# A change to a kernel

A Trainium2 kernel in raw Bass. Each change is traced through the code before it is run; then its result is given, and at the end why.

## The inputs

From the reference program:

~~~python
D_MODEL = 1024
BATCH = 1
SEQ = 512
DEPTH = 2
N_EVEN = (DEPTH + 1) // 2
N_ODD = DEPTH // 2
D_FF = 2816
MIX_WIDTH = D_MODEL
HALF = MIX_WIDTH // 2
CONV_WIDTH = 4
RG_WIDTH = HALF
RG_BLOCKS = 8
RG_BLK = RG_WIDTH // RG_BLOCKS
RG_C = 8.0
ML_HEADS = 4
ML_DH = HALF // ML_HEADS
ML_CHUNK = 64
ML_NORM_EPS = 1e-6
RK_WIDTH = HALF
RK_HEADS = 8
RK_DH = RK_WIDTH // RK_HEADS
RK_DECAY_LORA = 32
RK_A_LORA = 32
RK_G_LORA = 64
RK_NORM_EPS = 64e-5
GLA_HEADS = 4
GLA_DK = 64
GLA_DV = HALF // GLA_HEADS
GLA_GATE_LORA = 16
GLA_TAU = 16.0
GLA_CHUNK = 64
GLA_NORM_EPS = 1e-5
DEEPNORM_ALPHA = (2.0 * DEPTH) ** 0.25
DEEPNORM_BETA = (8.0 * DEPTH) ** -0.25
LN_EPS = 1e-5
EVEN_SIZES = (RG_WIDTH, RG_WIDTH, 2 * HALF, HALF, HALF, 2 * ML_HEADS)
EVEN_IN = sum(EVEN_SIZES)
RK_SIZES = (RK_WIDTH, RK_WIDTH, RK_WIDTH, RK_DECAY_LORA, RK_A_LORA, RK_G_LORA)
RK_IN = sum(RK_SIZES)
GLA_SIZES = (GLA_HEADS * GLA_DK, GLA_HEADS * GLA_DK, HALF, GLA_GATE_LORA, HALF)
GRID_W = 64
NA_KH = 8
def setup_inputs(seed=0):
    out = dict(first_inputs(seed))
    for name, value in second_inputs(seed + 1).items():
        if name != "x":
            out[name + "_2"] = value
    return out
def setup_inputs(seed=0):
    import zlib
    import numpy as np
    out = dict(_drawn_inputs(seed))
    spreads = {}
    factors = {'mem_norm_g_2': 2.716}
    for name, (base, spread) in spreads.items():
        noise = np.random.default_rng([zlib.crc32(name.encode()), seed]).standard_normal(out[name].shape)
        drawn = base * np.exp(spread * noise) if base else spread * noise
        out[name] = __import__('jax').numpy.asarray(drawn.astype(out[name].dtype))
    for name, factor in factors.items():
        out[name] = (out[name] * factor).astype(out[name].dtype)
    return out
~~~

## The kernel

This version passes the check below. Parts that the changes do not touch are left out, as marked.

~~~python
from contextlib import ExitStack, nullcontext
import numpy as np
import concourse.bass as bass
from concourse import mybir
from dataclasses import dataclass
F32 = mybir.dt.float32
F32R = mybir.dt.float32r
ALU = mybir.AluOpType
ACT = mybir.ActivationFunctionType
AX_X = mybir.AxisListType.X
P = 128
S = 512
D = 1024
KT = D // P
DEPTH = 2
DFF = 2816
FT = DFF // P
# ... lines 18 to 35 left out
    def __init__(self, sem, base=PRIME):
        self.sem, self.base = sem, base
    def at(self, n):
        return self.base + n
# ... lines 40 to 62 left out
    at = 0
# ... lines 64 to 113 left out
    at, out = 0, {}
# ... lines 115 to 123 left out
        at = start[name]
# ... lines 125 to 164 left out
    def wait(self, n=None):
# ... lines 166 to 186 left out
def program(nc, t):
# ... lines 188 to 191 left out
    with ctx:
        def sb(name, shape, dt=F32, scope=ctx):
            return scope.enter_context(nc.sbuf_tensor(name, shape, dt))
# ... lines 195 to 202 left out
        X = sb("X", [P, KT, S])
# ... lines 204 to 206 left out
        stats = sb("stats", [P, 2, S])
# ... lines 208 to 211 left out
        bank = [ctx.enter_context(nc.psum_tensor(f"bank{b}", [P, S], F32)) for b in range(8)]
        const = {name: consts[:, n, :] if n < 2 else mixer_consts[:, n - 2, :] for n, name in enumerate(const_names)}
        def col(name, n=0):
            return cols[:, col_at[name] + n:col_at[name] + n + 1]
# ... lines 216 to 224 left out
        half_psum, half_shifted, half_centred, half_squared, half_part, half_means, half_var, half_rstd = (
# ... lines 226 to 229 left out
        lead_scaled, lead_shifted, var_ready = signal("lead_scaled"), signal("lead_shifted"), signal("var_ready")
# ... lines 231 to 293 left out
        def linear(pe, out, s, at, kts, hi, lo, first=True, last=True, group=True):
            wh, wl = (w_hi[:, s, :], w_lo[:, s, :]) if isinstance(s, int) else s
            for n, k in enumerate(kts):
# ... lines 297 to 299 left out
                mm = pe.matmul(out, wl[:, w], hi(k), start=False, stop=last and n == len(kts) - 1,
                               skip_group_check=not group)
# ... lines 302 to 318 left out
        with stage_block() as block:
            @block.sync
            def _(sp):
# ... lines 322 to 324 left out
                for q in range(4):
                    sp.dma_start(quarter(raw[:, 0, :], q), quarter(t["weights"][0], q)).then_inc(first_raw[q], 16)
                    for k in (2 * q, 2 * q + 1):
                        sp.dma_start(X[:, k, :], t["x"][:, k, :]).then_inc(x_loaded[k], 16)
# ... lines 329 to 348 left out
        norm = [None]
        HS = S // 2
        halves = (slice(0, HS), slice(HS, S))
        def early_hi(act, nb, c, v):
            act.wait_ge(raw_loaded[c % 2], (c // 2 + 1) * 16)
            act.wait_ge(chunk_used.sem, PRIME + nb.gone)
            act.activation(nb.early[v][0], raw[:, c % 2, :], ACT.Copy).then_inc(hi_ready.sem, 1)
        def early_lo(dve, nb, c, v):
            dve.wait_ge(hi_ready.sem, PRIME + c + 1)
            dve.tensor_tensor(nb.early[v][1], raw[:, c % 2, :], nb.early[v][0].bitcast(F32),
                              ALU.subtract).then_inc(lo_ready.sem, 1)
# ... lines 360 to 365 left out
        def lead_vector(dve, n0):
            nb = norm[0]
            def centre(t, k):
                x = X[:, k, halves[t]]
                dve.tensor_tensor(x, x, bank[7 - t][:, 0:HS], ALU.subtract).then_inc(lead_shifted.sem, 1)
            def scale(t, k):
# ... lines 372 to 378 stand in the diff
                for k in range(KT):
                    if k + 1 < KT:
                        centre(t, k + 1)
                    if k == 0:
                        dve.wait_ge(half_rstd[nb.p].sem, half_rstd[nb.p].at(2 * t + 2))
# ... lines 384 to 400 stand in the diff
                    bias = col("ln_b", (nb.layer * 3 + nb.which) * KT + k)
                    act.wait_ge(lead_scaled.sem, lead_scaled.at(q + 1))
                    act.activation(x_hi[:, k, halves[t]], x, ACT.Identity, bias=bias).then_inc(x_ready.sem, 1)
                    act.activation(x, x, ACT.Identity, bias=bias).then_inc(rounded.sem, 1)
                    if t == 0:
                        if k == 0:
                            square_half(act, nb, 1, 0)
                        elif k == 4:
                            square_half(act, nb, 1, 1)
                        elif k == 7:
                            half_square(act, nb, 1)
                            half_scale(act, nb, 1)
            third_hi(act, n0 + 2)
# ... lines 414 to 421 stand in the diff
                                   ALU.subtract).then_inc(split_ready.sem, 1)
        def lead_tensor(pe, n0):
            nb = norm[0]
            pe.wait_ge(lo_ready.sem, PRIME + n0 + 1)
            for t in range(2):
                xt, yt = (lambda k: x_hi[:, k, halves[t]]), (lambda k: x_lo[:, k, halves[t]])
                for k in range(KT):
                    pe.wait_ge(split_ready.sem, split_ready.at(t * KT + k + 1))
                    for v in range(2):
                        mm = linear(pe, bank[v][:, halves[t]], nb.early[0], (v * KT + k) * P, [k], xt, yt, first=k == 0,
# ... lines 432 to 442 left out
        def whole_lead_scalar(act):
            for k in range(KT):
# ... lines 445 to 449 left out
                act.activation(x_hi[:, k, :], X[:, k, :], ACT.Copy).then_inc(rounded.sem, 1)
# ... lines 451 to 482 left out
        SHIFT = 4
        BEFORE = 6
        def shift_tensor(pe, acc, shift=SHIFT):
            if norm[0] is None:
                pe.wait_ge(loads_done, 48)
            pe.wait_ge(zsum_ready.sem, zsum_ready.at(shift - 1))
            pe.matmul(bank[6][:, :], const["mean_d"], acc, start=True, stop=True).then_inc(mean_ready.sem, 1)
        def centre_vector(dve, n, scale, b, before=BEFORE, shift=SHIFT):
            dve.scalar_tensor_tensor(out=X[:, n, :], in0=b[:, :], scalar=scale, in1=X[:, n, :],
# ... lines 492 to 496 left out
            for k in range(before) if n == before - 1 else [n]:
                dve.wait_ge(z_ready.sem, z_ready.at(k + 1))
                dve.scalar_tensor_tensor(out=X[:, k, :], in0=bank[6][:, :], scalar=-float(KT / shift), in1=X[:, k, :],
                                         op0=ALU.mult, op1=ALU.add).then_inc(centred.sem, 1)
        def square_scalar(act, k, accq, sq):
# ... lines 502 to 504 left out
            act.activation(sq[:, k % 2, :] if k else accq, X[:, k, :], ACT.Square).then_inc(square_ready.sem, 1)
        def half_sums(pe, nb, t):
            b = bank[7 - t]
            if t == 0:
                pe.wait_ge(part_ready.sem, part_ready.at(KT - 3))
# ... lines 510 to 518 stand in the diff
            pe.matmul(b[:, 0:HS], const["mean_d"], X[:, KT - 1, halves[t]], start=False, stop=True, skip_group_check=True)
            pe.wait_ge(half_squared[nb.p].sem, half_squared[nb.p].at(2 * t + 2))
            pe.matmul(b[:, HS:S], const["mean_d"], nb.sq[:, 1, halves[t]], start=False, stop=True,
                      skip_group_check=True).then_inc(half_means[nb.p].sem, 1)
        def half_tiles(pe, nb, tiles, hi, lo, first, c=None):
            part = lambda f, t: (lambda k: f(k)[:, halves[t]])
            for v, (s, at, ks) in enumerate(tiles):
                if c is not None:
                    pe.wait_ge(lo_ready.sem, PRIME + c + v + 1)
                linear(pe, bank[nb.banks[v]][:, 0:HS], s, at, ks, part(hi, 0), part(lo, 0), first=first, last=True,
                       group=False).then_inc(half_psum[nb.p].sem, 1)
            half_sums(pe, nb, 0)
            for v, (s, at, ks) in enumerate(tiles):
                pe.wait_ge(half_centred[nb.p].sem, half_centred[nb.p].at(v + 1))
                out, n = bank[nb.banks[v]][:, HS:S], 3
                mm = linear(pe, out, s, at, ks[:n], part(hi, 1), part(lo, 1), first=first, last=False, group=False)
                if v == 0:
                    half_stats(pe, nb, 0)
                mm = linear(pe, out, s, at + n * P, ks[n:], part(hi, 1), part(lo, 1), first=False, last=True, group=False)
                if nb.used[v] is None:
                    mm.then_inc(half_psum[nb.p].sem, 1)
                else:
                    mm.then_inc(chunk_used.sem, 1)
        def half_shift(dve, nb, shift=SHIFT):
            for k in (KT - 2, KT - 1):
                dve.scalar_tensor_tensor(out=X[:, k, :], in0=bank[6][:, :], scalar=-float(KT / shift), in1=X[:, k, :],
                                         op0=ALU.mult, op1=ALU.add).then_inc(half_shifted[nb.p].sem, 1)
        def half_residual(dve, nb, t, v):
            x = X[:, KT - 2 + v, halves[t]]
            if t == 0:
                dve.wait_ge(half_shifted[nb.p].sem, half_shifted[nb.p].at(v + 1))
                dve.wait_ge(half_psum[nb.p].sem, half_psum[nb.p].at(v + 1))
            elif nb.used[v] is None:
                dve.wait_ge(half_psum[nb.p].sem, half_psum[nb.p].at(3))
            else:
                dve.wait_ge(chunk_used.sem, PRIME + nb.used[v] + 1)
            dve.scalar_tensor_tensor(out=x, in0=bank[nb.banks[v]][:, halves[t]], scalar=nb.scale, in1=x,
                                     op0=ALU.mult, op1=ALU.add).then_inc(half_centred[nb.p].sem, 1)
        def half_variance(dve, nb, t):
            var = half_var[nb.p]
            dve.wait_ge(var.sem, var.at(2 * t + 1))
            dve.tensor_tensor(stats[:, 0, halves[t]], bank[7 - t][:, HS:S], stats[:, 1, halves[t]],
                              ALU.subtract).then_inc(var.sem, 1)
        def square_half(act, nb, t, v):
            act.wait_ge(half_centred[nb.p].sem, half_centred[nb.p].at(2 * t + v + 1))
            if t == 0:
                act.wait_ge(square_used.sem, square_used.at(KT - 4 + v))
            act.activation(nb.sq[:, v, halves[t]], X[:, KT - 2 + v, halves[t]], ACT.Square)\
                .then_inc(half_squared[nb.p].sem, 1)
        def half_part_sum(pool, nb, t):
            if t == 0:
                pool.wait_ge(part_ready.sem, part_ready.at(KT - 3))
                pool.wait_ge(square_used.sem, square_used.at(KT - 3))
            pool.wait_ge(half_centred[nb.p].sem, half_centred[nb.p].at(2 * t + 1))
            acc, accq = nb.acc[:, halves[t]], nb.accq[:, halves[t]]
            pool.tensor_tensor(acc, acc, X[:, KT - 2, halves[t]], ALU.add).then_inc(half_part[nb.p].sem, 1)
            pool.wait_ge(half_squared[nb.p].sem, half_squared[nb.p].at(2 * t + 1))
            pool.tensor_tensor(accq, accq, nb.sq[:, 0, halves[t]], ALU.add).then_inc(half_part[nb.p].sem, 1)
# ... lines 577 to 588 stand in the diff
                pool.wait_ge(zsum_ready.sem, zsum_ready.at(k - 1))
                pool.tensor_tensor(acc, acc if k > 1 else X[:, 0, :], X[:, k, :], ALU.add).then_inc(zsum_ready.sem, 1)
            for k in range(1, n):
                pool.wait_ge(centred.sem, centred.at(k + 1))
                pool.wait_ge(part_ready.sem, part_ready.at(k - 1))
                pool.tensor_tensor(acc, acc if k > 1 else X[:, 0, :], X[:, k, :], ALU.add).then_inc(part_ready.sem, 1)
                pool.wait_ge(square_ready.sem, square_ready.at(k + 1))
                pool.wait_ge(square_used.sem, square_used.at(k - 1))
# ... lines 597 to 603 stand in the diff
            n1 = n0 + FT
            c_next[0] = n1 + 2 * KT
            scope = ExitStack()
            with scope:
# ... lines 608 to 612 left out
                acc, accq, sq = prod[:, 0, :], prod[:, 1, :], silu
                hi, lo = x_parts()
                joined = norm[0] is not None
                lead_tiles = 2 * KT if joined else KT
                c6 = n1 + 2 * KT - 4
                nb = Boundary(l, which, 0.5 / ALPHA, (4, 5), (c6 + 2, c6 + 3), acc, accq, sq, 1 - norm[0].p if joined else 0,
                              tuple((wide(g_hi, k), wide(g_lo, k)) for k in (FH, FH + 4)), c6 + 2, True)
                with stage_block(True) as block:
# ... lines 621 to 625 left out
                    def _(pe):
# ... lines 627 to 639 left out
                        def down(i, v, first=False):
                            for u in range(2):
# ... lines 642 to 645 left out
                                linear(pe, bank[4 + v][:, :], s, 0, range(FH * u, FH * u + FH), g_tile(g_hi, first),
                                       g_tile(g_lo, first), first=u == 0, last=u == 1).then_inc(chunk_used.sem, 1)
# ... lines 648 to 669 left out
                    def _(act):
# ... lines 671 to 697 left out
                        for j in range(2 * BEFORE, 2 * KT - 1):
                            split2(j // 2, j % 2)
                            if j == 2 * BEFORE:
# ... lines 701 to 709 stand in the diff
                        def rest(i, u):
                            j = i * 2 + u
                            dve.wait_ge(act_ready.sem, act_ready.at(1) + j)
# ... lines 713 to 736 left out
                            centre_vector(dve, n, 0.5 / ALPHA, bank[4 + n % 2])
                        split2(BEFORE, 0)
                        half_shift(dve, nb)
# ... lines 740 to 747 stand in the diff
                            j = i * 2 + u
                            pool.wait_ge(rounded.sem, rounded.at(lead_tiles + 1) + j)
                            pool.tensor_tensor(g_lo[:, j, :], prod[:, u, :], g_hi[:, j, :].bitcast(F32),
# ... lines 751 to 756 left out
                        sums_pool(pool, acc, accq, sq, KT - 2)
                        half_part_sum(pool, nb, 0)
# ... lines 759 to 761 left out
            norm[0] = nb
        def part_of_output(pe, c0, i, kts, first):
            j, v = divmod(i, 2)
            c = c0 + j
            return linear(pe, bank[i][:, :], c % 2, (v * KT + kts[0]) * P, kts, *x_parts(), first=first, last=not first,
                          group=False)
        def mixer_out(l, begun, rest, ready):
# ... lines 769 to 772 left out
            with scope:
                nm = f"o{stage_no[0]}_"
                sq = sb(nm + "sq", [P, 2, S], F32, scope)
                sums = sb(nm + "sums", [P, 2, S], F32, scope)
                sb(nm + "below", [P, 14 * 256], F32, scope)
                early_his = sb(nm + "early_hi", [P, 2, CHUNK], F32R, scope)
                sb(nm + "between", [P, 28 * 256], F32, scope)
                early_los = sb(nm + "early_lo", [P, 2, CHUNK], F32R, scope)
# ... lines 781 to 784 left out
                with stage_block(True) as block:
# ... lines 786 to 810 left out
                    def _(act):
# ... lines 812 to 815 left out
                        for k in range(KT - 2):
                            square_scalar(act, k, accq, sq)
                            if k in (2, 4):
                                early_hi(act, nb, n0 + n + k // 2 - 1, k // 2 - 1)
                        for v in range(2):
                            square_half(act, nb, 0, v)
                    @block.vector
                    def _(dve):
                        split = ahead(split_lo, dve, n0, n, 1)
                        for j in range(n - 1):
                            if begun - 1 <= j < 2:
                                split(j // 2, j % 2)
                            for v in range(2):
                                if v == 0:
                                    dve.wait_ge(psum_ready.sem, psum_ready.at(j + 1))
                                else:
                                    dve.wait_ge(chunk_used.sem, PRIME + n0 + j + 1)
# ... lines 833 to 846 stand in the diff
                        dve.tensor_tensor(acc[:, halves[0]], acc[:, halves[0]], X[:, KT - 2, halves[0]], ALU.add)\
                            .then_inc(half_part[nb.p].sem, 1)
                        half_residual(dve, nb, 0, 1)
                        early_lo(dve, nb, n0 + n + 1, 1)
                    @block.gpsimd
                    def _(pool):
                        pool.wait_ge(z_ready.sem, z_ready.at(2))
                        pool.tensor_tensor(acc, X[:, 0, :], X[:, 1, :], ALU.add).then_inc(zsum_ready.sem, 1)
                        for k in range(1, KT - 2):
                            pool.wait_ge(square_ready.sem, square_ready.at(k + 1))
                            pool.wait_ge(square_used.sem, square_used.at(k - 1))
                            pool.tensor_tensor(accq, accq, sq[:, k % 2, :], ALU.add).then_inc(square_used.sem, 1)
                        pool.wait_ge(square_used.sem, square_used.at(KT - 3))
                        pool.wait_ge(half_squared[nb.p].sem, half_squared[nb.p].at(1))
                        pool.tensor_tensor(accq[:, halves[0]], accq[:, halves[0]], sq[:, 0, halves[0]], ALU.add)\
                            .then_inc(half_part[nb.p].sem, 1)
            end_stage(psum_ready=n - 1, **{**EARLY, "zsum_ready": 1})
            norm[0] = nb
# ... lines 865 to 871 left out
                def at(kb, *shape, rows=P):
                    n = int(np.prod(shape))
                    ap = arena[0:rows, kb * 256:kb * 256 + n]
                    return ap.rearrange("p (a b) -> p a b", b=shape[-1])
# ... lines 876 to 1106 left out
        def mlstm(at, U, QK, O, VT, fr, ucol):
# ... lines 1108 to 1112 left out
            sq, rs = at(32, 2, S), at(36, 2, S)
# ... lines 1114 to 1286 left out
        def odd_mixer(l):
            n0 = c_next[0]
            c_next[0] = n0 + ODD_TILES // 2
            with ExitStack() as scope:
                arena = sb("odd_arena", [P, 99 * 256], F32, scope)
                def at(kb, *shape, rows=P):
                    n = int(np.prod(shape))
                    ap = arena[0:rows, int(kb * 256):int(kb * 256) + n]
                    return ap if len(shape) == 1 else ap.rearrange("p (a b) -> p a b", b=shape[1])
                RK = at(0, 13, S)
# ... lines 1297 to 1303 left out
        def gla(n0, at, RK, one_less, OG, lora, scan_reset):
# ... lines 1305 to 1323 left out
            with stage_block(True) as block:
# ... lines 1325 to 1487 left out
                def _(dve):
# ... lines 1489 to 1496 left out
                    def shift(j):
                        dve.wait_ge(chunk_used.sem, PRIME + n0 + j + 1)
                        for v in range(2):
# ... lines 1500 to 1505 left out
                            last = dve.scalar_tensor_tensor(
# ... lines 1507 to 1591 left out
        def rwkv_features(n0, at, RK, one_less, KD, BI, BV, GO, last, masks, kappa, lora, reset):
# ... lines 1593 to 1601 left out
            with stage_block() as block:
# ... lines 1603 to 1649 left out
                def _(act):
# ... lines 1651 to 1671 left out
                    for k in range(4):
# ... lines 1673 to 1677 left out
                        act.activation(bonus_in[k], A[:, k, :], ACT.Identity, scale=col("rk_k_a", k),
                                       bias=one_less[:, 13 + k:14 + k]).then_inc(rows_ready.sem, 1)
# ... lines 1680 to 1695 left out
                def _(dve):
                    ch = Chain(dve, dve_chain)
                    def early(k):
                        r, key, sq = RK[:, k, :], RK[:, 4 + k, :], bonus_in[k]
# ... lines 1700 to 1746 left out
        def rwkv_solve(at, KD, BI, TT, low, OG, GO):
# ... lines 1748 to 1752 left out
            sq, rs = at(88, 2, S), at(92, 2, S)
            H4 = 4
            with stage_block() as block:
# ... lines 1756 to 1783 left out
                def _(act):
# ... lines 1785 to 1796 left out
                    def gain(h):
# ... lines 1798 to 1850 left out
        def rwkv_chunks(at, RK, KD, BI, BV, TT, last, strict, incl, lora):
# ... lines 1852 to 1870 left out
            with stage_block() as block:
                @block.tensor
                def _(pe):
# ... lines 1874 to 1955 left out
                    def output(b):
# ... lines 1957 to 1959 left out
                        for h in TURNS:
                            pe.matmul(o(h, slice(0, P)), VT[:, cells(h)], A2[:, h, :], start=h % 4 == 0, stop=False,
                                      skip_group_check=True)
                        for h in TURNS:
                            pe.matmul(o(h, slice(0, P)), SA[:, cells(h)], A1[:, h, :], start=False, stop=False,
                                      skip_group_check=True)
# ... lines 1966 to 1989 left out
                def _(act):
# ... lines 1991 to 2000 left out
                    def norm_(b):
                        sq, rs = RK[:, 0:4, tokens(b)], RK[:, 4:8, tokens(b)]
# ... lines 2003 to 2134 left out
        sum_tile, FACTOR = stats[:, 0, :], stats[:, 1, :]
        post = [None]
        SPLIT = KT - 2
        def of_next(gain, l, k):
            return col(gain, l * KT + k)
        def next_vector(dve, work, gain, l, acc, n0):
            ln, nb = post[0] is None, post[0] or norm[0]
            def centre(t, k):
                x = X[:, k, halves[t]]
                dve.tensor_tensor(x, x, bank[7 - t][:, 0:HS], ALU.subtract).then_inc(lead_shifted.sem, 1)
            def scale(t, k):
# ... lines 2146 to 2155 stand in the diff
                dve.wait_ge(y_ready.sem, y_ready.at(t * KT + k + 1))
                dve.tensor_tensor(x, x, work[:, k, halves[t]], ALU.add).then_inc(x_ready.sem, 1)
            def low(t, k):
                h = halves[t]
                dve.wait_ge(rounded.sem, rounded.at(t * KT + k + 1))
                dve.scalar_tensor_tensor(out=x_lo[:, k, h], in0=X[:, k, h], scalar=of_next(gain, l, k),
# ... lines 2162 to 2167 stand in the diff
                elif not ln:
                    dve.wait_ge(half_rstd[nb.p].sem, half_rstd[nb.p].at(2 * t + 2))
                first(t, 0)
                for k in range(KT + (2 if gain else 0)):
                    if k + 1 < KT:
                        first(t, k + 1)
                    if ln and k == 0:
                        dve.wait_ge(half_rstd[nb.p].sem, half_rstd[nb.p].at(2 * t + 2))
                    if k < KT:
                        second(t, k)
                    if gain and k >= LAG:
                        low(t, k - LAG)
                    if ln and t == 0 and k == KT:
                        half_variance(dve, nb, 1)
                    if t == 0 and k == (0 if ln else 2):
# ... lines 2183 to 2189 stand in the diff
            for k in range(1, KT):
                dve.wait_ge(square_ready.sem, square_ready.at(KT + k + 1))
                dve.wait_ge(square_used.sem, square_used.at(k - 1))
# ... lines 2193 to 2195 left out
        def next_scalar(act, work, gain, l, acc, n0):
            ln, nb = post[0] is None, post[0] or norm[0]
            def squares(t):
# ... lines 2199 to 2210 stand in the diff
                    x, q = X[:, k, halves[t]], t * KT + k
                    if ln:
                        act.wait_ge(lead_scaled.sem, lead_scaled.at(q + 1))
                        act.activation(x, x, ACT.Identity, bias=col("ln_b", (nb.layer * 3 + nb.which) * KT + k))\
                            .then_inc(x_ready.sem, 1)
                    if gain:
                        act.wait_ge(x_ready.sem, x_ready.at(q + 1))
                        act.activation(x_hi[:, k, halves[t]], x, ACT.Copy, scale=of_next(gain, l, k)).then_inc(rounded.sem, 1)
                    if t == 0:
                        if k == (0 if ln else 1):
                            (square_half if ln else post_square)(act, nb, 1, 0)
                        elif k == 4:
                            (square_half if ln else post_square)(act, nb, 1, 1)
                        elif k == 6:
                            if ln:
# ... lines 2226 to 2228 left out
                        elif k == 7 and ln:
                            half_scale(act, nb, 1)
                if gain:
# ... lines 2232 to 2234 left out
            if gain:
                act.wait_ge(raw_loaded[n0 % 2], (n0 // 2 + 2) * 16)
                act.wait_ge(chunk_used.sem, PRIME + n0 + (1 if nb.early[0] is None else -1))
                act.activation(w_hi[:, n0 % 2, :], raw[:, n0 % 2, :], ACT.Copy).then_inc(hi_ready.sem, 1)
        def next_tensor(pe, acc, n0):
            ln, nb = post[0] is None, post[0] or norm[0]
# ... lines 2241 to 2267 left out
                        pe.matmul(bank[7][:, :], const["mean_d"], acc, start=True, stop=True).then_inc(mean_ready.sem, 1)
# ... lines 2269 to 2286 left out
        def finish_scalar(act, work, n, b, squares=0, used=0):
            if n:
                act.wait_ge(square_used.sem, square_used.at(used + n - 1))
            act.activation(FACTOR if n else sum_tile, b[:, :], ACT.Square).then_inc(square_ready.sem, 1)
# ... lines 2291 to 2297 left out
        def post_tiles(pe, nb, tiles, hi, lo, first, c=None, used=0):
            part = lambda f, t: (lambda k: f(k)[:, halves[t]])
            n = 4
            for v, (s, at, ks) in enumerate(tiles):
# ... lines 2302 to 2305 left out
                if v == 1:
                    pe.wait_ge(square_used.sem, square_used.at(used + SPLIT - 1))
                    for t in range(2):
                        mm = pe.matmul(bank[7 - t][:, 0:HS], const["mean_d"], sum_tile[:, halves[t]], start=True, stop=False,
                                       skip_group_check=True)
                    mm.then_inc(half_part[nb.p].sem, 1)
                linear(pe, out, s, at + n * P, ks[n:], part(hi, 0), part(lo, 0), first=False, last=True, group=False)\
                    .then_inc(half_psum[nb.p].sem, 1)
            for v, (s, at, ks) in enumerate(tiles):
                pe.wait_ge(half_centred[nb.p].sem, half_centred[nb.p].at(v + 1))
# ... lines 2316 to 2319 left out
                mm = linear(pe, out, s, at + n * P, ks[n:], part(hi, 1), part(lo, 1), first=False, last=True, group=False)
                if nb.used[v] is None:
                    mm.then_inc(half_psum[nb.p].sem, 1)
                else:
                    mm.then_inc(chunk_used.sem, 1)
        def post_stats(pe, nb, t):
            pe.wait_ge(half_squared[nb.p].sem, half_squared[nb.p].at(2 * t + 2))
            b = bank[7 - t][:, 0:HS]
            pe.matmul(b, const["mean_d"], sum_tile[:, halves[t]], start=False, stop=False, skip_group_check=True)
            pe.matmul(b, const["mean_d"], FACTOR[:, halves[t]], start=False, stop=True, skip_group_check=True)\
                .then_inc(half_means[nb.p].sem, 1)
        def post_square(act, nb, t, v):
            if t == 0:
                act.wait_ge(half_psum[nb.p].sem, half_psum[nb.p].at(v + 1))
                act.wait_ge(half_part[nb.p].sem, half_part[nb.p].at(1))
            elif nb.used[v] is None:
                act.wait_ge(half_psum[nb.p].sem, half_psum[nb.p].at(3))
            else:
                act.wait_ge(chunk_used.sem, PRIME + nb.used[v] + 1)
            act.activation((sum_tile, FACTOR)[v][:, halves[t]], bank[nb.banks[v]][:, halves[t]], ACT.Square)\
                .then_inc(half_squared[nb.p].sem, 1)
        def post_copy(dve, nb, t, v):
# ... lines 2342 to 2353 stand in the diff
        M = 256
        SCALE = 64.0 ** -0.5
        def attention(l, work):
# ... lines 2357 to 2368 left out
        def project_qkv(l, n0, n, nkv, Q, KM, VM, o_hi, o_lo, work, factor):
            with ExitStack() as scope:
# ... lines 2371 to 2379 left out
                with stage_block(True) as block:
                    @block.sync
                    def _(sp):
                        for j in range(n + nkv):
# ... lines 2384 to 2387 left out
                            elif j == 2:
                                sp.wait_ge(x_ready.sem, x_ready.at(2 * KT))
                                sp.dma_start(x_kept, X[:, :, :]).then_inc(x_stored.sem, 16)
# ... lines 2391 to 2449 left out
                    def _(dve):
                        split = ahead(split_lo, dve, n0, n + nkv, 1)
                        next_vector(dve, work, "g_pre_mix_2", l, acc, n0)
                        for j in range(n + nkv):
# ... lines 2454 to 2466 left out
                            if j == APPLY - 1:
                                dve.wait_ge(scale_ready.sem, scale_ready.at(4))
                                for k in range(KT):
                                    dve.scalar_tensor_tensor(out=msq[:, k, :], in0=mem[:, k, :], scalar=col("mem_norm_g_2", k),
                                                             in1=mfac[:, :], op0=ALU.mult, op1=ALU.mult)\
# ... lines 2472 to 2479 stand in the diff
                            pool.tensor_tensor(msq[:, 0, :], msq[:, 0, :], msq[:, k, :], ALU.add).then_inc(part_ready.sem, 1)
                        for k in range(KT):
                            pool.wait_ge(floor_ready.sem, floor_ready.at(k + 1))
# ... lines 2483 to 2490 left out
        def attend(l, Q, KM, VM, o_hi, o_lo, work, factor):
# ... lines 2492 to 2502 left out
            ident = const["identity"]
# ... lines 2504 to 2521 left out
            with ExitStack() as scope:
# ... lines 2523 to 2529 left out
                bias = [flat(work[:, 6:8, :])[:, 0:768], flat(stats[:, :, :])[:, 0:768]]
# ... lines 2531 to 2555 left out
                with stage_block() as block:
# ... lines 2557 to 2589 left out
                    def _(pe):
                        def gate_steps(lo_, hi_):
                            for q in range(lo_, hi_):
# ... lines 2593 to 2599 left out
                                mm = linear(pe, bank[6 + k % 2][:, :], c % 2, (k % 2 * KT + kt) * P, [kt], hi, lo,
                                            first=kt == 0, last=kt == KT - 1)
# ... lines 2602 to 2651 left out
                        def values(p):
# ... lines 2653 to 2656 left out
                            for j in range(n):
                                for r in range(2):
                                    if kind == "d":
                                        v = VB[:, 0, j, half[r]] if j < 4 else VB[:, j - 3, y, half[r]]
                                        out, first, last = slice(0, P), j == 0, j == n - 1
                                    else:
                                        at = 64 * (2 * hp + r)
                                        v = VA[:, 4 * y + j, at:at + 64] if kind == "a" else VM[:, j % 2, at:at + 64]
                                        out, first, last = slice(j // 2 * P, j // 2 * P + P), j % 2 == 0, j % 2 == 1
# ... lines 2666 to 2943 left out
        def conv_ffn(l, work):
# ... lines 2945 to 2947 left out
            with ExitStack() as scope:
# ... lines 2949 to 2960 left out
                with stage_block(True) as block:
# ... lines 2962 to 3003 left out
                    def _(act):
                        split = ahead(split_hi, act, n0, FT, 1)
                        def half_taps(i, u):
                            j = i * 2 + u
                            for n, (out, off, signal_) in enumerate(((ca, 0, conv_a), (cb, FT, conv_b))):
                                act.wait_ge(signal_.sem, signal_.at(1) + j * 2)
                                act.activation(out[:, u, :], bank[2 * u + n][:, :], ACT.Identity,
                                               bias=ccol("conv_b_2", l * 2 * FT + off + j),
# ... lines 3012 to 3160 left out
        at = 64 * (b % 2)
# ... lines 3162 to 3164 left out
def lay_out_rpb(rpb):
    tile, first = np.arange(4), np.array([0, 8, 24, 32])
    c, r, kc, kr = np.ogrid[:16, :8, :32, :8]
    parts = []
    for n in tile:
        col, key = 16 * n + c, first[n] + kc
        start = np.clip(col - 8, 0, 48)
        seen = np.broadcast_to((key >= start) & (key < start + 16), (16, 8, 32, 8))
        at = np.broadcast_to(kr - r + 7, seen.shape), np.where(seen, key - col + 15, 0)
# ... lines 3174 to 3212 left out
~~~

## The check

Each version is built for the chip and then run in the instruction-level simulator with its race detector on. The run must end, and the outputs must be finite and agree with the reference within bounds. A version can fail by a data race, a semaphore race, a deadlock, NaN or inf, wrong values, a read of memory that it has not written, or a refusal by the build. The simulator fills memory that was never written with NaN and refuses most reads of bytes that still belong to an earlier tile. The race detector takes semaphore waits and drains, with what follows from them, as order. Queue order serves between TensorE's matmuls and transposes, except in the row-tile case below; on another engine it does not order a compute instruction's write after an earlier compute instruction's read, whatever the distance. It also counts as data races, when nothing orders them, two engines on one PSUM bank and 32-partition quadrant, reads included; two matmuls from different row tiles of one tiling mode into one bank and quadrant; and two Pool instructions in which different Q7 cores both read or both write the same 16 partitions, the cores being counted from each operand's start partition. A wait on an engine's compute instruction covers its earlier compute instructions. Most reads of SBUF or PSUM bytes last written under another tensor's name are refused, padding included.

## Change 1, to the kernel above

~~~diff
--- before.py
+++ after.py
@@ -372,7 +372,9 @@
                 x = X[:, k, halves[t]]
                 dve.wait_ge(lead_shifted.sem, lead_shifted.at(t * KT + k + 1))
                 dve.scalar_tensor_tensor(out=x, in0=x, scalar=col("ln_g", (nb.layer * 3 + nb.which) * KT + k),
-                                         in1=stats[:, 0, halves[t]], op0=ALU.mult, op1=ALU.mult).then_inc(lead_scaled.sem, 1)
+                                         in1=rstd_of(nb, t), op0=ALU.mult, op1=ALU.mult).then_inc(lead_scaled.sem, 1)
+            if nb.one_early:
+                early_lo(dve, nb, n0 + 1, 1)
             for t in range(2):
                 half_variance(dve, nb, t)
                 centre(t, 0)
@@ -384,17 +386,15 @@
                     scale(t, k)
                     if t == 0 and k == 0:
                         half_residual(dve, nb, 1, 0)
-                    elif t == 0 and k == 2 and nb.one_early:
-                        early_lo(dve, nb, n0 + 1, 1)
                     elif t == 0 and k == 4:
                         half_residual(dve, nb, 1, 1)
             third_lo(dve, n0 + 2)
         def lead_scalar(act, n0):
             nb = norm[0]
+            if nb.one_early:
+                early_hi(act, nb, n0 + 1, 1)
             half_square(act, nb, 0)
             half_scale(act, nb, 0)
-            if nb.one_early:
-                early_hi(act, nb, n0 + 1, 1)
             for t in range(2):
                 for k in range(KT):
                     x, q = X[:, k, halves[t]], t * KT + k
@@ -414,8 +414,6 @@
         def lead_pool(pool):
             nb = norm[0]
             for q in range(2 * KT):
-                if q == 2:
-                    half_part_sum(pool, nb, 1)
                 k, t = q % KT, halves[q // KT]
                 pool.wait_ge(rounded.sem, rounded.at(q + 1))
                 pool.tensor_tensor(x_lo[:, k, t], X[:, k, t], x_hi[:, k, t].bitcast(F32),
@@ -510,9 +508,16 @@
                 pe.wait_ge(square_used.sem, square_used.at(KT - 3))
             else:
                 pe.wait_ge(half_centred[nb.p].sem, half_centred[nb.p].at(4))
-            pe.wait_ge(half_part[nb.p].sem, half_part[nb.p].at(2 * t + 2))
+            if t == 0:
+                pe.wait_ge(half_part[nb.p].sem, half_part[nb.p].at(2))
             pe.matmul(b[:, 0:HS], const["mean_d"], nb.acc[:, halves[t]], start=True, stop=False, skip_group_check=True)
             pe.matmul(b[:, HS:S], const["mean_d"], nb.accq[:, halves[t]], start=False, stop=False, skip_group_check=True)
+            if t == 1:
+                pe.matmul(b[:, 0:HS], const["mean_d"], X[:, KT - 2, halves[1]], start=False, stop=False,
+                          skip_group_check=True)
+                pe.wait_ge(half_squared[nb.p].sem, half_squared[nb.p].at(3))
+                pe.matmul(b[:, HS:S], const["mean_d"], nb.sq[:, 0, halves[1]], start=False, stop=False,
+                          skip_group_check=True)
         def half_stats(pe, nb, t):
             b = bank[7 - t]
             pe.wait_ge(half_centred[nb.p].sem, half_centred[nb.p].at(2 * t + 2))
@@ -577,12 +582,15 @@
         def half_square(act, nb, t):
             act.wait_ge(half_means[nb.p].sem, half_means[nb.p].at(t + 1))
             act.activation(stats[:, 1, halves[t]], bank[7 - t][:, 0:HS], ACT.Square).then_inc(half_var[nb.p].sem, 1)
+        def rstd_of(nb, t):
+            first, second = (2, 4) if nb.banks == (4, 5) else (4, 5)
+            return bank[second][:, 0:HS] if t else bank[first][:, HS:S]
         def half_scale(act, nb, t):
-            rstd, var, done = stats[:, 0, halves[t]], half_var[nb.p], half_rstd[nb.p]
+            log, var, done = stats[:, 0, halves[t]], half_var[nb.p], half_rstd[nb.p]
             act.wait_ge(var.sem, var.at(2 * t + 2))
-            act.activation(rstd, rstd, ACT.Ln, bias=col("eps_deepnorm")).then_inc(done.sem, 1)
+            act.activation(log, log, ACT.Ln, bias=col("eps_deepnorm")).then_inc(done.sem, 1)
             act.wait_ge(done.sem, done.at(2 * t + 1))
-            act.activation(rstd, rstd, ACT.Exp, scale=-0.5).then_inc(done.sem, 1)
+            act.activation(rstd_of(nb, t), log, ACT.Exp, scale=-0.5).then_inc(done.sem, 1)
         def sums_pool(pool, acc, accq, sq, n=KT - 1, shift=SHIFT):
             for k in range(1, shift):
                 pool.wait_ge(z_ready.sem, z_ready.at(k + 1))
@@ -597,7 +605,7 @@
                 pool.tensor_tensor(accq, accq, sq[:, k % 2, :], ALU.add).then_inc(square_used.sem, 1)
         EARLY = dict(zsum_ready=SHIFT - 1, mean_ready=1, centred=KT - 2, square_ready=KT - 2, square_used=KT - 3,
                      part_ready=KT - 3, z_ready=KT - 2)
-        LATE = dict(half_psum=2, half_shifted=2, half_centred=4, half_squared=4, half_part=4, half_means=2, half_var=4,
+        LATE = dict(half_psum=2, half_shifted=2, half_centred=4, half_squared=4, half_part=2, half_means=2, half_var=4,
                     half_rstd=4)
         def swiglu(l, which):
             n0 = c_next[0]
@@ -701,9 +709,9 @@
                                 for k in range(BEFORE):
                                     square_scalar(act, k, accq, sq)
                         act.preload_act_table_set(LOG_EXP)
+                        square_half(act, nb, 0, 0)
                         early_hi(act, nb, n1 + 2 * KT, 0)
-                        for v in range(2):
-                            square_half(act, nb, 0, v)
+                        square_half(act, nb, 0, 1)
                     @block.vector
                     def _(dve):
                         split = ahead(split_lo, dve, n0, FT, 1)
@@ -740,8 +748,8 @@
                         split2(BEFORE, 1)
                         split2(BEFORE + 1, 0)
                         half_residual(dve, nb, 0, 0)
+                        half_residual(dve, nb, 0, 1)
                         early_lo(dve, nb, n1 + 2 * KT, 0)
-                        half_residual(dve, nb, 0, 1)
                     @block.gpsimd
                     def _(pool):
                         def body(i, u):
@@ -833,14 +841,14 @@
                                 centre_vector(dve, 2 * j + v, 1.0 / ALPHA, bank[2 * (j % 2) + v], 4, 2)
                                 if (j, v) == (1, 1):
                                     split(1, 0)
+                                    half_shift(dve, nb, 2)
                                 for k in {3: (1, 2, 3), 4: (4,), 5: (5,)}.get(2 * j + v, ()):
                                     dve.wait_ge(centred.sem, centred.at(k + 1))
                                     dve.wait_ge(part_ready.sem, part_ready.at(k - 1))
                                     dve.tensor_tensor(acc, acc if k > 1 else X[:, 0, :], X[:, k, :], ALU.add)\
                                         .then_inc(part_ready.sem, 1)
-                            if j == 1:
-                                early_lo(dve, nb, n0 + n, 0)
-                        half_shift(dve, nb, 2)
+                                if (j, v) == (2, 0):
+                                    early_lo(dve, nb, n0 + n, 0)
                         half_residual(dve, nb, 0, 0)
                         dve.wait_ge(part_ready.sem, part_ready.at(KT - 3))
                         dve.wait_ge(half_centred[nb.p].sem, half_centred[nb.p].at(1))
@@ -2146,10 +2154,10 @@
                 x = X[:, k, halves[t]]
                 dve.wait_ge(lead_shifted.sem, lead_shifted.at(t * KT + k + 1))
                 dve.scalar_tensor_tensor(out=x, in0=x, scalar=col("ln_g", (nb.layer * 3 + nb.which) * KT + k),
-                                         in1=stats[:, 0, halves[t]], op0=ALU.mult, op1=ALU.mult).then_inc(lead_scaled.sem, 1)
+                                         in1=rstd_of(nb, t), op0=ALU.mult, op1=ALU.mult).then_inc(lead_scaled.sem, 1)
             def gained(t, k):
                 z = work[:, k, halves[t]]
-                dve.scalar_tensor_tensor(out=z, in0=z, scalar=of_next(nb.gain, nb.layer, k), in1=FACTOR[:, halves[t]],
+                dve.scalar_tensor_tensor(out=z, in0=z, scalar=of_next(nb.gain, nb.layer, k), in1=post_factor_of(t),
                                          op0=ALU.mult, op1=ALU.mult).then_inc(y_ready.sem, 1)
             def residual(t, k):
                 x = X[:, k, halves[t]]
@@ -2162,6 +2170,8 @@
                                          in1=x_hi[:, k, h].bitcast(F32), op0=ALU.mult,
                                          op1=ALU.subtract).then_inc(split_ready.sem, 1)
             first, second = (centre, scale) if ln else (gained, residual)
+            if ln and nb.one_early and gain:
+                early_lo(dve, nb, n0 + 1, 1)
             for t in range(2):
                 if ln and t == 0:
                     half_variance(dve, nb, t)
@@ -2183,7 +2193,7 @@
                         (half_residual if ln else post_copy)(dve, nb, 1, 0)
                     elif t == 0 and k == (4 if ln else 5):
                         (half_residual if ln else post_copy)(dve, nb, 1, 1)
-                    elif t == 0 and k == 3 and nb.one_early and gain:
+                    elif t == 0 and k == 3 and nb.one_early and gain and not ln:
                         early_lo(dve, nb, n0 + 1, 1)
             if not gain:
                 return
@@ -2199,12 +2209,14 @@
                 for k in range(KT):
                     act.activation((work[:, k, :] if k else acc)[:, halves[t]], X[:, k, halves[t]], ACT.Square)\
                         .then_inc(square_ready.sem, 1)
+            if nb.one_early and gain and ln:
+                early_hi(act, nb, n0 + 1, 1)
             if ln:
                 half_square(act, nb, 0)
                 half_scale(act, nb, 0)
             else:
                 post_factor(act, nb, 0)
-            if nb.one_early and gain:
+            if nb.one_early and gain and not ln:
                 early_hi(act, nb, n0 + 1, 1)
             for t in range(2):
                 for k in range(KT):
@@ -2342,12 +2354,14 @@
             work = nb.early[2]
             dve.wait_ge(half_squared[nb.p].sem, half_squared[nb.p].at(2 * t + v + 1))
             dve.tensor_copy(work[:, SPLIT + v, halves[t]], bank[nb.banks[v]][:, halves[t]]).then_inc(half_centred[nb.p].sem, 1)
+        def post_factor_of(t):
+            return bank[7 - t][:, HS:S]
         def post_factor(act, nb, t):
             f, done = FACTOR[:, halves[t]], half_rstd[nb.p]
             act.wait_ge(half_means[nb.p].sem, half_means[nb.p].at(t + 1))
             act.activation(f, bank[7 - t][:, 0:HS], ACT.Ln, bias=col("eps_rms")).then_inc(done.sem, 1)
             act.wait_ge(done.sem, done.at(2 * t + 1))
-            act.activation(f, f, ACT.Exp, scale=-0.5).then_inc(done.sem, 1)
+            act.activation(post_factor_of(t), f, ACT.Exp, scale=-0.5).then_inc(done.sem, 1)
         FINISH = dict(square_ready=SPLIT, square_used=SPLIT - 1, z_ready=SPLIT)
         POST = dict(half_psum=2, half_centred=4, half_squared=4, half_part=1, half_means=2, half_rstd=4)
         QA, KA, QB, KB, QM, VALUES_A, VALUES_B = 0, 3, 6, 9, 12, 14, 17
@@ -2472,8 +2486,6 @@
                                         .then_inc(weight_ready.sem, 1)
                     @block.gpsimd
                     def _(pool):
-                        if post[0] is None:
-                            half_part_sum(pool, norm[0], 1)
                         for k in range(1, KT):
                             pool.wait_ge(weight_arg.sem, weight_arg.at(k + 1))
                             pool.wait_ge(part_ready.sem, part_ready.at(k - 1))
~~~

### Trace

1. Hunks in order.
- `lead_vector`: `scale` reads `rstd_of(nb, t)` (PSUM) instead of `stats[:, 0]`; `early_lo` moves to the head.
- `lead_scalar`: `early_hi` moves before `half_square`.
- `lead_pool`, `project_qkv` pool: `half_part_sum(pool, nb, 1)` removed.
- `half_sums`: `half_part` wait only for t=0; for t=1 two new matmuls into bank 6 read `X[:, 6]` and `nb.sq[:, 0]`.
- `rstd_of`, `half_scale`: Exp writes bank 2/4 (banks (4,5)) or bank 4/5 (otherwise).
- `LATE`: `half_part` 4 to 2.
- `swiglu`: `early_hi` between the two `square_half`; `early_lo` after both residuals.
- `mixer_out` vector: `half_shift` moves to (j,v)=(1,1); `early_lo` to (2,0).
- `next_vector`, `next_scalar`: PSUM operands, `early_*` at the head when `ln`.
- `post_factor`: Exp writes `bank[7 - t][:, HS:S]`.

2. Operand legality. `scale` and `gained` have SBUF `in0`, a pointer scalar and one PSUM tensor input. The Trainium skill, "PSUM — Partial Sum Buffer", allows VectorE one PSUM tensor input and ScalarE a 4-byte write; both are F32. The new matmuls use the same `const["mean_d"]` with F32 moving operands of 256 columns, inside one bank. No space grows.

3. `half_part` count. t=0 gives two increments (pool twice in `swiglu`; vector once and pool once in `mixer_out`). t=1 gave two more and is gone: total 2, as `LATE` says. The only wait left is `at(2)` for t=0. `POST` keeps 1.

4. Waits that left with `half_part_sum(pool, nb, 1)`: `half_centred.at(3)` and `half_squared.at(3)`. TensorE now waits `half_centred.at(4)`, which covers the residuals (1,0) and (1,1), both VectorE, and `half_squared.at(3)` before reading `sq[:, 0, halves[1]]`. Accumulation in bank 6: the first matmul `start=True` clears the bank's bits, `accq` overwrites `HS:S`, the rest add. Sum is acc (k=0..5) + X6 + X7, unchanged. Can `centre(1, 6)` overwrite X6 too early? It follows `half_rstd.at(4)`, which follows `half_means.at(2)`, a later matmul. Deadlock? `half_squared` 3 comes from `square_half(act, nb, 1, 0)` at t=0, k=0, needing only residual (1,0). No cycle. Pool's `x_lo` loop lost no wait it needed: it keeps `rounded.at(q + 1)`.

5. `rstd_of` after `swiglu`, banks (4,5). t=0: ScalarE writes `bank[2][:, HS:S]` after `var.at(2)`, which follows `half_means.at(1)`, a matmul of `half_stats(0)`, later than all earlier matmuls. Earlier VectorE reads of bank 2 precede `half_variance` on VectorE, and the wait on it covers them. VectorE reads follow `half_rstd.at(2)`. t=1: ScalarE writes `bank[4][:, 0:HS]` after `var.at(4)`; `half_variance(1)` comes after residual (1,0), the last read of bank 4, and `half_means.at(2)` follows the v=0 tile matmuls. Those lines close both. The printed lines of `lead_tensor` write banks 0 and 1; later writes to banks 2 and 4 are left out, and `split_ready.at(16)` stands behind every `scale` through `rounded` and `lead_scaled`.

6. `rstd_of` after `mixer_out`. With `bank[2 * (j % 2) + v]`, j=0,1,2 use banks 0-1, 2-3, 0-1, so the last pair falls on 2-3; `nb.banks` is left out. `part_of_output` writes `bank[i]` for begun tiles, all earlier on TensorE. rstd goes to `bank[4][:, HS:S]` then `bank[5][:, 0:HS]`, different banks, so the t=1 write at ScalarE k=7 does not meet VectorE's t=0 reads. In the `next_*` path ScalarE's `half_scale(1)` waits `var.at(4)` likewise. What `next_tensor` writes is mostly left out.

7. `post_factor_of`. ScalarE: wait `half_means.at(t+1)`, Ln reads `bank[7-t][:, 0:HS]`, wait `done.at(2t+1)`, Exp writes `HS:S` of the same bank. `post_stats` is the last printed matmul group there. VectorE `gained(t, k)` follows `half_rstd.at(2t + 2)`. t=0 uses bank 7, t=1 bank 6: while VectorE reads 7, TensorE's `post_stats(1)` and ScalarE use 6. Does `pe.matmul(bank[7][:, :], const["mean_d"], acc, ...)` in `next_tensor` collide? `acc` is summed after `square_ready.at(KT + k + 1)`; squares of X follow `x_ready`, from `residual`, later on VectorE than `gained`. Its own wait is left out, but it must follow `acc`. A benefit: FACTOR half t is still written by Ln only after `post_stats` read it.

8. `half_shift` at (1,1) in `mixer_out`. It reads bank 6 and rewrites X6, X7 with no wait of its own. `centre_vector(..., 3, ..., 4, 2)` with n = before − 1 = 3 has just read bank 6, behind the `mean_ready` wait (lines left out), so the mean is ready. Other readers of X6/X7 in this stage before the residuals: zsum uses X0, X1 only; squares k<6. Earlier writers belong to the prior stage or precede the matmuls that `psum_ready` covers. `half_residual(0, v)` still waits `half_shifted.at(v+1)`. TensorE's `half_sums(1)` rewrite of bank 6 follows `half_centred.at(4)`, now further behind the read.

9. `early_lo(n0+n, 0)` at (2,0). It waits `hi_ready` PRIME+n0+n+1, from `early_hi` after `square_scalar(2)`, needing `centred.at(3)`, given at (1,1). Moving it later, after tile 4, adds no cycle. Does `hi_ready` order change? ScalarE order in `mixer_out` is untouched.

10. `swiglu` tail. ScalarE: square(0,0), `early_hi`, square(0,1). VectorE: residual 0, residual 1, `early_lo`. `early_hi` waits `chunk_used` PRIME+`nb.gone` = c6+2 chunks, met before `half_tiles`. `half_stats(0)` needs `half_squared.at(2)`, behind `early_hi`, whose `raw_loaded` needs `lo_ready` of chunk c−2, split by `split2(BEFORE, 1)`/`split2(BEFORE + 1, 0)` before the residuals. `lo_ready` order stays: splits, then early. No cycle.

11. Head-of-stage `early_hi(n0+1, 1)`. It needs `raw_loaded[(n0+1)%2]`: the load waits for chunk n0−1's split, finished in the previous stage. Chunk n0+1's DMA issue is left out. Does the write of `nb.early[1][0]` (`wide(g_hi, FH + 4)`) meet a TensorE read? Before, it stood after `half_scale(0)`, thus behind `half_means.at(1)`, issued during tile v=0's second half. Now its own wait on TensorE is `chunk_used` ≥ c6+2. Chunks run (i,u) = n1+2i+u; c6 = n1+12, so c6+2 means chunks to n1+13 are used. Which of the last pair's chunks run first is left out; g tiles FH.. belong to u=1 unless order is swapped. The previous stage already writes `wide(g_hi, FH)` under the same wait while `half_tiles` still runs, and the old position also preceded the tile v=0 remainder and v=1; so `half_tiles` cannot read that region. For tiles FH+4 onward the same `gone` bound is the printed guard; `wide` and the tile list are left out. `early_lo` at VectorE's head waits `hi_ready` PRIME+n0+2; TensorE's remaining `half_tiles` wait `half_centred.at(1), at(2)`, given earlier. No cycle.

12. Weighing. No printed line leaves an access unordered or a count unmet. The riskiest new access is ScalarE's Exp into `bank[4][:, 0:HS]`, a bank the output tile just used; `act.wait_ge(var.sem, var.at(2 * t + 2))` closes it, since `half_variance(1)` follows residual (1,0). Residual risk lies in TensorE writes to banks 2, 4, 5, 6 in left-out lines of `next_tensor`, which would be a data race. The forecast is a pass.

Verdict before the run: it passes the check (chance of passing: 62 in 100).

### Result

The version passed the check.

## Why change 1 passed

A near version failed with a data race:

~~~text
PsumBankConflict: PSUM bank conflict (core 0): Activation WRITE(bank7) and the earlier DVE READ(bank7) both use PSUM bank 7, partitions 0-31, and nothing orders them: the earlier instruction is DVE instruction #84 and engine Activation is only synchronized with DVE instructions through #82.
Prior Instruction I-2432 : DVE TensorTensor out=[dt.float32@X_set+512:[[4096, 128], [1, 256]]] in=[dt.float32@X_set+512:[[4096, 128], [1, 256]], dt.float32@bank7_set:[[512, 128], [1, 256]]] op=AluOpType.subtract  update:S[lead_shifted]++1
[cut]
~~~

From that version to this one (the hunks that bear on the fault; one other is left out):

~~~diff
--- before.py
+++ after.py
@@ -373,5 +373,5 @@
                 dve.wait_ge(lead_shifted.sem, lead_shifted.at(t * KT + k + 1))
                 dve.scalar_tensor_tensor(out=x, in0=x, scalar=col("ln_g", (nb.layer * 3 + nb.which) * KT + k),
-                                         in1=rstd_of(t), op0=ALU.mult, op1=ALU.mult).then_inc(lead_scaled.sem, 1)
+                                         in1=rstd_of(nb, t), op0=ALU.mult, op1=ALU.mult).then_inc(lead_scaled.sem, 1)
             if nb.one_early:
                 early_lo(dve, nb, n0 + 1, 1)
@@ -583,6 +583,7 @@
             act.wait_ge(half_means[nb.p].sem, half_means[nb.p].at(t + 1))
             act.activation(stats[:, 1, halves[t]], bank[7 - t][:, 0:HS], ACT.Square).then_inc(half_var[nb.p].sem, 1)
-        def rstd_of(t):
-            return bank[7 - t][:, HS:S]
+        def rstd_of(nb, t):
+            first, second = (2, 4) if nb.banks == (4, 5) else (4, 5)
+            return bank[second][:, 0:HS] if t else bank[first][:, HS:S]
         def half_scale(act, nb, t):
             log, var, done = stats[:, 0, halves[t]], half_var[nb.p], half_rstd[nb.p]
@@ -590,5 +591,5 @@
             act.activation(log, log, ACT.Ln, bias=col("eps_deepnorm")).then_inc(done.sem, 1)
             act.wait_ge(done.sem, done.at(2 * t + 1))
-            act.activation(rstd_of(t), log, ACT.Exp, scale=-0.5).then_inc(done.sem, 1)
+            act.activation(rstd_of(nb, t), log, ACT.Exp, scale=-0.5).then_inc(done.sem, 1)
         def sums_pool(pool, acc, accq, sq, n=KT - 1, shift=SHIFT):
             for k in range(1, shift):
@@ -2155,8 +2155,8 @@
                 dve.wait_ge(lead_shifted.sem, lead_shifted.at(t * KT + k + 1))
                 dve.scalar_tensor_tensor(out=x, in0=x, scalar=col("ln_g", (nb.layer * 3 + nb.which) * KT + k),
-                                         in1=rstd_of(t), op0=ALU.mult, op1=ALU.mult).then_inc(lead_scaled.sem, 1)
+                                         in1=rstd_of(nb, t), op0=ALU.mult, op1=ALU.mult).then_inc(lead_scaled.sem, 1)
             def gained(t, k):
                 z = work[:, k, halves[t]]
-                dve.scalar_tensor_tensor(out=z, in0=z, scalar=of_next(nb.gain, nb.layer, k), in1=rstd_of(t),
+                dve.scalar_tensor_tensor(out=z, in0=z, scalar=of_next(nb.gain, nb.layer, k), in1=post_factor_of(t),
                                          op0=ALU.mult, op1=ALU.mult).then_inc(y_ready.sem, 1)
             def residual(t, k):
@@ -2355,4 +2355,6 @@
             dve.wait_ge(half_squared[nb.p].sem, half_squared[nb.p].at(2 * t + v + 1))
             dve.tensor_copy(work[:, SPLIT + v, halves[t]], bank[nb.banks[v]][:, halves[t]]).then_inc(half_centred[nb.p].sem, 1)
+        def post_factor_of(t):
+            return bank[7 - t][:, HS:S]
         def post_factor(act, nb, t):
             f, done = FACTOR[:, halves[t]], half_rstd[nb.p]
@@ -2360,5 +2362,5 @@
             act.activation(f, bank[7 - t][:, 0:HS], ACT.Ln, bias=col("eps_rms")).then_inc(done.sem, 1)
             act.wait_ge(done.sem, done.at(2 * t + 1))
-            act.activation(rstd_of(t), f, ACT.Exp, scale=-0.5).then_inc(done.sem, 1)
+            act.activation(post_factor_of(t), f, ACT.Exp, scale=-0.5).then_inc(done.sem, 1)
         FINISH = dict(square_ready=SPLIT, square_used=SPLIT - 1, z_ready=SPLIT)
         POST = dict(half_psum=2, half_centred=4, half_squared=4, half_part=1, half_means=2, half_rstd=4)
~~~

The exposed place is the new PSUM write in `half_scale`, `act.activation(rstd_of(nb, t), log, ACT.Exp, ...)`. Its latest order against VectorE is `act.wait_ge(var.sem, var.at(2 * t + 2))`, which covers VectorE through `half_variance` and no further. Right after it, VectorE issues `centre(t, 0)` and `centre(t, 1)`, both reading `bank[7 - t][:, 0:HS]`, before it waits on `half_rstd`.

The near version returned `bank[7 - t][:, HS:S]` from `rstd_of`. Its message names a subtract on `X_set+512` (k=1, first half) updating `lead_shifted`, which is `centre(0, 1)`, as #84, with ScalarE synchronized through #82, likely `half_variance`. The bank 7 write is the Exp of `half_scale`: among the printed ScalarE lines only the two Exps write bank 7, and the one in `post_factor` still does so in the version that passed. The columns are disjoint, but the Trainium skill, "PSUM — Partial Sum Buffer", states that two engines on one bank and quadrant collide whatever the columns. The message agrees.

The line that keeps this version right is `first, second = (2, 4) if nb.banks == (4, 5) else (4, 5)`: `centre` reads none of those banks. For t=1 after `swiglu`, the bank 4 read in `half_residual(dve, nb, 1, 0)` precedes `half_variance`, so `var.at(4)` covers it. Before the change the same `centre` reads were safe because the Exp wrote SBUF.

`post_factor_of` keeps bank 7 − t safely: that path runs `gained`, not `centre`, and only after `half_rstd.at(2 * t + 2)`. Behaviour on the chip: not run.

The trace in hindsight. Step 5 decided it, testing the Exp's banks 2 and 4 against what `var.at(2)` and `var.at(4)` cover. The trace never noted that `centre(t, 0)` and `centre(t, 1)` lie outside that wait, which is why banks 7 and 6 had to be avoided.

Left-out lines or guesses carried step 5 (earlier reads of bank 2, the rest of `lead_tensor`), step 6 (`nb.banks`), step 7 (the wait before the bank 7 matmul in `next_tensor`), step 8 (the `mean_ready` wait), step 10 (`nb.gone`, the loads) and step 11 (`wide`, the chunk order). The pass settles, for the simulator, the doubt in step 12 about TensorE writes in `next_tensor` and the early `early_hi` write in step 11.

To carry over. When a ScalarE result moves from SBUF into PSUM, list the other engines' accesses to that bank, in any columns, that are issued after the instruction its last wait covers and before they wait on it. Free columns in a bank still being read are not free.
